# A change to a kernel

A Trainium2 kernel in raw Bass. Each change is traced through the code before it is run; then its result is given, and at the end why.

## The inputs

From the reference program:

~~~python
D_MODEL = 1024
BATCH = 1
SEQ = 256
DEPTH = 1
DEC_BATCH = 8
DEC_SEQ = 1
PAST_LEN = 2048
PAGE_SIZE = 128
D_MIX = D_MODEL
D_GMLP = D_MIX // 2
D_LRU = D_MIX - D_GMLP
GMLP_GROUPS = 4
GMLP_GROUP_DIM = D_GMLP // GMLP_GROUPS
CHUNK = 128
LRU_HEADS = 8
LRU_HEAD_DIM = D_LRU // LRU_HEADS
CONV_W = 4
LRU_C = 8.0
N_EXPERTS = 32
TOP_K = 4
D_FF_EXPERT = D_MODEL
SWIGLU_LIMIT = 7.0
SWIGLU_ALPHA = 1.702
PLE_DIM = 256
EPS = 1e-6
D_IN = 2 * D_GMLP + 2 * D_LRU
kernel_name = "hymba_gmlp_rglru_moe_decode_step"
F32 = jnp.float32
_drawn_inputs = setup_inputs
def setup_inputs(seed: int = 0) -> dict:
    key = jax.random.key(seed)
    ks = iter(jax.random.split(key, 40))
    nrm = lambda shape, s=1.0: jax.random.normal(next(ks), shape, F32) * s
    gain = lambda shape: 1.0 + nrm(shape, 0.05)
    u = jax.random.uniform(next(ks), (DEPTH, D_LRU), F32, 0.9, 0.999)
    s_root = u ** (1.0 / LRU_C)
    lam = jnp.log(s_root) - jnp.log1p(-s_root)
    return {
        "x_prompt": nrm((BATCH, SEQ, D_MODEL)),
        "x_sample": nrm((DEC_BATCH, DEC_SEQ, D_MODEL)),
        "state_conv": nrm((DEPTH, DEC_BATCH, CONV_W - 1, D_LRU)),
        "state_lru": nrm((DEPTH, DEC_BATCH, D_LRU), 0.5),
        "p_prompt": nrm((DEPTH, BATCH, SEQ, PLE_DIM)),
        "p_sample": nrm((DEPTH, DEC_BATCH, DEC_SEQ, PLE_DIM)),
        "g_mix": gain((DEPTH, D_MODEL)),
        "w_in": nrm((DEPTH, D_MODEL, D_IN), D_MODEL ** -0.5),
        "g_v": gain((DEPTH, D_GMLP)),
        "w_s": nrm((DEPTH, GMLP_GROUPS, CHUNK, CHUNK), 0.5 * CHUNK ** -0.5),
        "b_s": 1.0 + nrm((DEPTH, GMLP_GROUPS, CHUNK), 0.1),
        "conv_w": nrm((DEPTH, CONV_W, D_LRU), CONV_W ** -0.5),
        "conv_b": nrm((DEPTH, D_LRU), 0.01),
        "w_a": nrm((DEPTH, LRU_HEADS, LRU_HEAD_DIM, LRU_HEAD_DIM), LRU_HEAD_DIM ** -0.5),
        "b_a": nrm((DEPTH, LRU_HEADS, LRU_HEAD_DIM), 0.01),
        "w_x": nrm((DEPTH, LRU_HEADS, LRU_HEAD_DIM, LRU_HEAD_DIM), LRU_HEAD_DIM ** -0.5),
        "b_x": nrm((DEPTH, LRU_HEADS, LRU_HEAD_DIM), 0.01),
        "lam": lam,
        "g_oa": gain((DEPTH, D_GMLP)),
        "g_ob": gain((DEPTH, D_LRU)),
        "w_out": nrm((DEPTH, D_MIX, D_MODEL), D_MIX ** -0.5),
        "g_ffn": gain((DEPTH, D_MODEL)),
        "w_r": nrm((DEPTH, D_MODEL, N_EXPERTS), D_MODEL ** -0.5),
        "b_r": nrm((DEPTH, N_EXPERTS), 0.01),
        "w1": nrm((DEPTH, N_EXPERTS, D_MODEL, 2 * D_FF_EXPERT), D_MODEL ** -0.5),
        "b1": nrm((DEPTH, N_EXPERTS, 2 * D_FF_EXPERT), 0.01),
        "w2": nrm((DEPTH, N_EXPERTS, D_FF_EXPERT, D_MODEL), D_FF_EXPERT ** -0.5),
        "b2": nrm((DEPTH, N_EXPERTS, D_MODEL), 0.01),
        "g_ple": gain((DEPTH, D_MODEL)),
        "w_pg": nrm((DEPTH, D_MODEL, D_MODEL), D_MODEL ** -0.5),
        "b_pg": nrm((DEPTH, D_MODEL), 0.01),
        "w_pp": nrm((DEPTH, PLE_DIM, D_MODEL), PLE_DIM ** -0.5),
        "g_final": gain((D_MODEL,)),
    }
def setup_inputs(seed=0):
    import zlib
    import numpy as np
    out = dict(_drawn_inputs(seed))
    spreads = {}
    factors = {'b_a': 21.362,
     'b_x': 5.457,
     'b_r': 2.996,
     'b1': 8.0,
     'b2': 8.0,
     'g_ple': 8.0,
     'b_pg': 64.0}
    for name, (base, spread) in spreads.items():
        noise = np.random.default_rng([zlib.crc32(name.encode()), seed]).standard_normal(out[name].shape)
        drawn = base * np.exp(spread * noise) if base else spread * noise
        out[name] = __import__('jax').numpy.asarray(drawn.astype(out[name].dtype))
    for name, factor in factors.items():
        out[name] = (out[name] * factor).astype(out[name].dtype)
    return out
~~~

## The kernel

This version passes the check below. Parts that the changes do not touch are left out, as marked.

~~~python
from contextlib import ExitStack
import concourse.bass as bass
from concourse import mybir
ALU = mybir.AluOpType
ACT = mybir.ActivationFunctionType
AX = mybir.AxisListType
F32 = mybir.dt.float32
BF16 = mybir.dt.bfloat16
I32 = mybir.dt.int32
P = 128
VECTOR_ROWS = {"g_mix": (0, 8), "g_ffn": (8, 8), "g_ple": (16, 8), "conv_w": (24, 16), "conv_b": (40, 4),
               "lam": (44, 4), "b_a": (48, 4), "b_x": (52, 4), "g_oa": (56, 4), "g_ob": (60, 4)}
N_VECTOR_ROWS = 64
def decode_step(nc, a, out):
    SEQ, D = a["x_prompt"].shape[1:]
    NS = a["x_sample"].shape[0]
    DL = a["state_lru"].shape[2]
    NE, FF2 = a["w1"].shape[1], a["w1"].shape[3]
    FF = FF2 // 2
    PLE = a["w_pp"].shape[1]
    TAPS = a["conv_w"].shape[1]
    HEADS, HD = a["w_a"].shape[1], a["w_a"].shape[2]
    GROUPS = a["w_s"].shape[1]
# ... lines 24 to 27 left out
    T = SEQ + NS
    TILES = [(t, P) for t in range(SEQ // P)] + [(SEQ // P, NS)]
    NT = len(TILES)
    KD = D // P
    NB = DL // P
    HALF = 512
    assert D == 2 * HALF and FF == D and SEQ == 2 * P and GROUPS == NB and HD * 2 == P
    CAP = 64
    MAX_ROUNDS = -(-T // CAP)
    STEPS = NE * MAX_ROUNDS
    W1_SLOTS, W2_SLOTS = KD, FF // P // 2
# ... lines 39 to 45 stand in the diff
            return stack.enter_context(nc.sbuf_tensor(name, shape, dt))
        def sem(name):
            return ctx.enter_context(nc.semaphore(name))
        bank = [ctx.enter_context(nc.psum_tensor(f"bank{i}", [P, HALF], F32)) for i in range(8)]
        ring = sb("ring", [P, SLOTS, FF2])
        h = sb("h", [P, NT, D])
        hn = sb("hn", [P, NT, D])
        nT = sb("nT", [P, KD, T])
        b1_parts = sb("b1_parts", [P, FF2], BF16)
        ident = sb("ident", [P, P])
# ... lines 56 to 64 left out
        eps_col = sb("eps_col", [P, 1])
        sumsq = sb("sumsq", [P, NT])
        squares = sb("squares", [P, 2])
        rms = sb("rms", [P, NT])
        rstd = sb("rstd", [P, NT])
# ... lines 70 to 75 left out
        mix = ExitStack()
        NL = NE + TOP_K
        router_words = NT * (2 * NL + 5 * NE + NE // 2 + 8 + 2) + 8 + NT * PLE + PLE // P * T + 280 + 64
        lg = sb("lg", [P, NT, NL], stack=mix)
# ... lines 80 to 89 left out
        rounds = sb("rounds", [P, 8], stack=mix)
# ... lines 91 to 99 stand in the diff
        decay = sb("decay", [P, NB, T], stack=mix)
# ... lines 101 to 108 stand in the diff
        sums = sb("sums", [2 * NB, T], stack=mix)
# ... lines 110 to 117 left out
        wr = sb("wr", [P, KD, NE], stack=mix)
        br_row = sb("br_row", [P, NE], stack=mix)
# ... lines 120 to 125 stand in the diff
        pick = sb("pick", [P, NT, CAP], BF16, stack=moe)
        wpick = sb("wpick", [P, NT, 2 * CAP], stack=moe)
# ... lines 128 to 140 stand in the diff
        bpg = sb("bpg", [P, D], stack=moe)
        gfin = sb("gfin", [P, D], stack=moe)
        moe.close()
# ... lines 144 to 153 left out
        w_pp = ring[:, W1_SLOTS - 1, :].rearrange("p (k n) -> p k n", k=PLE // P)
# ... lines 155 to 163 left out
        router_in = sem("router_in")
# ... lines 165 to 171 left out
        stored = sem("stored")
# ... lines 173 to 177 left out
        turned = sem("turned")
# ... lines 179 to 184 stand in the diff
        rows_turned = sem("rows_turned")
        nT_dve = sem("nT_dve")
        nT_act = sem("nT_act")
# ... lines 188 to 218 left out
        yarstd_made = sem("yarstd_made")
        ya_ready = sem("ya_ready")
        b1_ready = sem("b1_ready")
# ... lines 222 to 227 left out
        picked_ready = sem("picked_ready")
# ... lines 229 to 234 stand in the diff
        moe_zeroed = sem("moe_zeroed")
# ... lines 236 to 248 left out
        wpick_turned = sem("wpick_turned")
        wpickT_ready = sem("wpickT_ready")
        y_ready = sem("y_ready")
        spread = sem("spread")
        h_added = sem("h_added")
# ... lines 254 to 258 left out
        pw_made = sem("pw_made")
        pw_ready = sem("pw_ready")
# ... lines 261 to 267 left out
        def vcol(name, k):
            return vecT[:, VECTOR_ROWS[name][0] + k:VECTOR_ROWS[name][0] + k + 1]
        def halves(n):
            return slice(n * HALF, (n + 1) * HALF)
        block = ctx.enter_context(nc.Block())
        @block.sync
        def _(sp):
            def load(dst, src, s, single_elements=False):
                sp.dma_start(dst, src, allow_slow_non_contiguous=single_elements).then_inc(s, 16)
# ... lines 277 to 283 left out
            for name, (r0, n) in VECTOR_ROWS.items():
                src = a[name][0]
                if name in ("b_a", "b_x"):
                    src = src.rearrange("(r q) j -> r (q j)", q=2)
                elif name == "conv_w":
                    src = src.rearrange("k (r j) -> (k r) j", j=P)
                else:
                    src = src.rearrange("(r j) -> r j", j=P)
# ... lines 292 to 297 left out
            for dst, name in ((wab, "w_a"), (wxb, "w_x")):
                src = a[name][0].rearrange("(b q) i j -> q i b j", q=2)
# ... lines 300 to 309 left out
            sp.wait_ge(rows_turned, KD)
# ... lines 311 to 317 left out
            def load_slot(j, e):
                if j < W1_SLOTS:
                    src = a["w1"][0][bass.ds(e, 1)][:, j * P:(j + 1) * P, :].rearrange("e p n -> p (e n)")
                    sp.dma_start(ring[:, j, :], src).then_inc(slot_in[j], 16)
                else:
                    m = j - W1_SLOTS
                    src = a["w2"][0][bass.ds(e, 1)][:, 2 * m * P:(2 * m + 2) * P, :].rearrange(
                        "e (q p) n -> p (e q) n", p=P)
                    sp.dma_start(ring[:, j, :].rearrange("p (q n) -> p q n", q=2), src).then_inc(slot_in[j], 16)
# ... lines 327 to 346 left out
            sp.wait_ge(h_added, NT)
            sp.wait_ge(stored, 16 * 6)
# ... lines 349 to 374 left out
            sp.wait_ge(stored, 16 * 12)
        @block.gpsimd
        def _(pool):
            pool_count = [0]
            def link(ins):
                pool_count[0] += 1
                ins.then_inc(pool_done, 1)
                pool.wait_ge(pool_done, pool_count[0])
# ... lines 383 to 396 left out
            link(pool.tensor_tensor(b1_rows, b1_rows, b1_parts[0:NE, :], ALU.subtract))
# ... lines 398 to 410 stand in the diff
            count = [0]
            def link(ins):
                count[0] += 1
                ins.then_inc(act_done, 1)
# ... lines 415 to 435 stand in the diff
            for blk in range(NB):
                z = bank[blk]
                act.wait_ge(z_made, blk + 1)
                act.activation(xpad[:, blk, 3:3 + SEQ], z[:, 0:SEQ], ACT.Copy).then_inc(z_taken, 1)
                act.activation(xpad[:, blk, 3 + SEQ:].rearrange("p (s k) -> p s k", k=4)[:, :, 3], z[:, SEQ:T],
                               ACT.Copy).then_inc(z_taken, 1)
            act.wait_ge(lam_abs_ready, 1)
            act.activation(lamt[:, 2, :], lamt[:, 1, :], ACT.Exp, scale=-1.0).then_inc(lam_exp_ready, 1)
            act.wait_ge(turned, 3)
            act.activation(wsT[:].rearrange("p g t -> p (g t)"), bank[7][:], ACT.Copy).then_inc(wsT_ready, 1)
# ... lines 446 to 449 left out
            def take_gate(dst, bias, first):
                for blk in range(NB):
                    act.wait_ge(gates_made, first + blk + 1)
# ... lines 453 to 468 left out
            act.activation(th[:], th[:], ACT.Sqrt).then_inc(mult_ready, 1)
# ... lines 470 to 474 left out
            act.activation(vss[:], vss[:], ACT.Sqrt, bias=eps_col[:], scale=1.0 / P).then_inc(vrms_ready, 1)
            take_gelu(yb, 2, (3,))
            act.wait_ge(news_turned, 1)
            act.activation(news_rows[:], bank[7][0:36, :], ACT.Copy).then_inc(news_taken, 1)
# ... lines 479 to 484 left out
            act.activation(sums[0:GROUPS, :], bank[4][0:GROUPS, 0:T], ACT.Sqrt, bias=eps_col[0:GROUPS, :],
                           scale=1.0 / P).then_inc(yarms_ready, 1)
# ... lines 487 to 521 stand in the diff
                    act.activation(pw[:, t, halves(m)], bank[4 + 2 * t + m][:], ACT.Copy).then_inc(pw_ready, 1)
            for m in range(2):
                act.wait_ge(pw_made, NT)
                act.activation(pw[0:NS, 2, halves(m)], bank[1][32 * m:32 * m + NS, :], ACT.Copy).then_inc(pw_ready, 1)
            act.wait_ge(steps_ready, 1)
            n = act.value_load(n_steps[0:1, 0:1], min_val=NE, max_val=STEPS)
            with act.Fori(0, n) as i:
                act.wait_ge(gmin_ready, i + 1)
                act.activation(sig[:], gmin[:], ACT.Sigmoid, scale=ALPHA).then_inc(sig_ready, 1)
                act.wait_ge(act_turned, i + 1)
                act.activation(actT[:], bank[3][:], ACT.Copy).then_inc(actT_ready, 1)
                act.wait_ge(wpick_turned, i + 2)
                act.activation(wpickT[:], bank[0][:, 0:T], ACT.Copy).then_inc(wpickT_ready, 1)
                act.wait_ge(slots_free, (i + 1) * SLOTS)
                act.activation(y[:], bank[2][:], ACT.Copy).then_inc(y_ready, 1)
            for t in range(2):
                act.wait_ge(tail_turned, 2 * t + 2)
                for c in range(4):
                    act.activation(nT[:, 4 + c, t * P:(t + 1) * P], bank[3 + 4 * t][:, c * P:(c + 1) * P],
                                   ACT.Identity, scale=vcol("g_ple", 4 + c)).then_inc(tail_nT_act, 1)
            for t, rows in TILES:
                act.wait_ge(h_added, n * (2 * NT) + NT + 2 * t + 2)
                square_rows(t, rows, y_out[:, t, :])
            root_means()
            for i, t in enumerate(GATE_ORDER):
# ... lines 547 to 557 left out
                act.activation(rms[0:rows, t:t + 1], sumsq[0:rows, t:t + 1], ACT.Sqrt, bias=eps_col[0:rows, :],
                               scale=1.0 / D).then_inc(rms_ready, 1)
        @block.vector
        def _(dve):
            count = [0]
            def link(ins):
                count[0] += 1
                ins.then_inc(dve_done, 1)
                dve.wait_ge(dve_done, count[0])
            dve.memset(eps_col[:], EPS).then_inc(zeroed, 1)
            dve.memset(sumsq[:], 1.0).then_inc(zeroed, 1)
# ... lines 569 to 574 left out
            dve.scalar_tensor_tensor(out=junk, in0=h[:, 1, :], scalar=1.0, in1=h[:, 1, :], op0=ALU.mult,
                                     op1=ALU.mult, accum_out=sumsq[:, 1:2]).then_inc(square_mid, 1)
# ... lines 577 to 586 left out
            dve.memset(pos[:], -1.0)
# ... lines 588 to 605 stand in the diff
            dve.tensor_copy(pastT[:].rearrange("p b r -> p (b r)"), bank[1][:, 0:NB * 32]).then_inc(pastT_ready, 1)
            dve.wait_ge(pastT_ready, 1)
            sam = xpad[:, :, 3 + SEQ:].rearrange("p b (s k) -> p b s k", k=4)
# ... lines 609 to 681 left out
            dve.tensor_copy(news[:, :, 3 + 3 * NS:4 + 4 * NS], rg[:, :, SEQ - 1:T]).then_inc(news_ready, 1)
# ... lines 683 to 696 left out
            dve.reciprocal(sums[:], sums[:]).then_inc(ybrstd_ready, 1)
# ... lines 698 to 701 left out
            for g in range(GROUPS):
# ... lines 703 to 705 left out
                dve.tensor_tensor(xc[:, g, :], ya[:, g, :], ya[:, g, :], ALU.mult).then_inc(yasq_ready, 1)
# ... lines 707 to 710 left out
            dve.reciprocal(sums[0:GROUPS, :], sums[0:GROUPS, :]).then_inc(yarstd_ready, 1)
            for g in range(GROUPS):
# ... lines 713 to 719 stand in the diff
                        ins = dve.tensor_tensor(h[:, t, halves(m)], bank[MIX_BANKS[t] + m][:], h[:, t, halves(m)],
                                                ALU.add)
                else:
                    for q in range(2):
                        for m in range(2):
                            r0 = 32 * (2 * q + m)
                            ins = dve.tensor_tensor(h[0:NS, 2, halves(m)], bank[MIX_BANKS[t]][r0:r0 + NS, :],
                                                    h[0:NS, 2, halves(m)], ALU.add)
# ... lines 728 to 744 stand in the diff
            for t in range(NT):
                link(dve.max(top[:, t, :], lg[:, t, :]))
            dve.tensor_scalar(negmax[:], top[:, :, TOP_K], -1.0, None, ALU.mult).then_inc(negmax_ready, 1)
            for t in range(NT):
# ... lines 749 to 754 stand in the diff
            link(dve.reciprocal(exsum[:], exsum[:]))
# ... lines 756 to 761 stand in the diff
            dve.wait_ge(places_made, 1)
# ... lines 763 to 784 left out
            def make_xgT(step):
                dve.wait_ge(gathered, step + 1)
                dve.tensor_tensor(xgT[:], bank[3][:].rearrange("p (k s) -> p k s", k=KD),
                                  g_ffn_wide, ALU.mult).then_inc(xgT_ready, 1)
            g0 = VECTOR_ROWS["g_ffn"][0]
            g_ffn_wide = vecT[:, g0:g0 + KD].unsqueeze(2).to_broadcast([P, KD, CAP])
            make_places(0)
# ... lines 792 to 800 stand in the diff
            link(dve.memset(rounds[:, 6:7], 0.0))
            link(dve.tensor_scalar(rounds[:, 1:MAX_ROUNDS], rounds[:, 1:MAX_ROUNDS], rounds[:, 0:1], None, ALU.is_lt))
# ... lines 803 to 809 stand in the diff
            for r in range(1, MAX_ROUNDS):
                make_places(r)
            make_xgT(0)
            def add_tile(t, rows, first_bank, products, added):
                dve.wait_ge(spread, products)
                dve.wait_ge(h_added, added)
                for m in range(2):
                    src = bank[first_bank + m]
                    dve.tensor_tensor(h[0:rows, t, halves(m)], src[0:rows, :], h[0:rows, t, halves(m)], ALU.add
                                      ).then_inc(h_added, 1)
            def add_samples(first_bank, products, added):
                dve.wait_ge(spread, products)
                dve.wait_ge(h_added, added)
                for m in range(2):
                    dve.tensor_tensor(h[0:NS, 2, halves(m)], bank[first_bank][32 * m:32 * m + NS, :],
                                      h[0:NS, 2, halves(m)], ALU.add).then_inc(h_added, 1)
# ... lines 826 to 843 left out
            with dve.Fori(0, n) as i:
# ... lines 845 to 853 left out
                dve.tensor_scalar(gmin[:], bank[0][:], LIMIT, None, ALU.min).then_inc(gmin_ready, 1)
                dve.wait_ge(slots_free, i * SLOTS + W1_SLOTS)
                dve.tensor_scalar(uclip[:], bank[1][:], LIMIT, -LIMIT, ALU.min, ALU.max).then_inc(uclip_ready, 1)
# ... lines 857 to 862 left out
                dve.tensor_tensor(act_sb[:], gu[:], sig[:], ALU.mult).then_inc(act_ready, 1)
# ... lines 864 to 869 left out
            turned_to_nT(0)
# ... lines 871 to 877 stand in the diff
            for i, t in enumerate(GATE_ORDER):
                rows = TILES[t][1]
                for m in range(2):
                    dve.wait_ge(plegate_made, 2 * i + m + 1)
                    src = bank[GATE_BANKS[t] + m][:] if t < 2 else bank[GATE_BANKS[t]][32 * m:32 * m + NS, :]
# ... lines 883 to 892 left out
                for m in range(2):
                    dve.wait_ge(plegate_ready, 2 * i + m + 1)
                    link(dve.tensor_tensor(gate[0:rows, t, halves(m)], gate[0:rows, t, halves(m)],
                                           pw[0:rows, t, halves(m)], ALU.mult))
                    dve.tensor_tensor(h[0:rows, t, halves(m)], gate[0:rows, t, halves(m)], h[0:rows, t, halves(m)],
                                      ALU.add).then_inc(h_final, 1)
# ... lines 899 to 905 stand in the diff
                                             scalar=rstd[0:rows, t:t + 1], in1=gfin[0:rows, halves(m)], op0=ALU.mult,
# ... lines 907 to 931 stand in the diff
            ins.then_inc(turned, 1)
            def project(b):
# ... lines 934 to 943 stand in the diff
                    wait_nT(0, k)
                    ins = pe.matmul(bank[b % 4][:, 0:T], w_in[g][:, k, blk * P:(blk + 1) * P], nT[:, k, :],
                                    start=(k == 0), stop=(k == KD - 1))
                ins.then_inc(z_made, 1)
            def gates(w, first):
                for blk in range(NB):
# ... lines 950 to 952 left out
                    elif blk == NB - 1:
                        pe.wait_ge(wsT_ready, 1)
                    pe.matmul(bank[4 + blk][:, 0:T], w[:, blk, :], xc[:, blk, :], start=True, stop=True
# ... lines 956 to 962 stand in the diff
            ins.then_inc(turned, 1)
            project(NB)
            project(NB + 1)
# ... lines 966 to 979 left out
            project(2 * NB + 3)
            pe.wait_ge(news_ready, 1)
            for blk in range(NB):
# ... lines 983 to 1001 stand in the diff
                s = bank[4 + g]
                pe.wait_ge(yb_ready, g + 1)
                pe.matmul(s[:, 0:T], ident[0:GROUPS, g:g + 1].to_broadcast([GROUPS, P]), bs_rows[:], start=True,
                          stop=False, skip_group_check=True)
                for t in range(2):
                    pe.matmul(s[:, t * P:(t + 1) * P], vt[:, t, cols], wsT[:, g, :], start=False, stop=False,
# ... lines 1008 to 1014 stand in the diff
                    ins = pe.matmul(bank[MIX_BANKS[t] + m][:], src[:, t * P:(t + 1) * P], w_out[:, k, halves(m)],
                                    start=first, stop=last)
                return ins
# ... lines 1018 to 1025 left out
                return ins
            pe.wait_ge(wout_in, 16)
# ... lines 1028 to 1039 stand in the diff
                pe.matmul(bank[4 + g][:, 0:T], ident[0:GROUPS, g:g + 1].to_broadcast([GROUPS, P]),
                          sums[0:GROUPS, :], start=True, stop=True).then_inc(yarstd_made, 1)
# ... lines 1042 to 1058 left out
            small_tile(bank[MIX_BANKS[2]], lambda k: (ya[:, k, :] if k < NB else yb[:, k - NB, :])[:, SEQ:T], w_out,
                       KD).then_inc(mixed_made, 1)
            for g in range(GROUPS):
# ... lines 1062 to 1078 stand in the diff
            def embed(t):
                for k in range(PLE // P):
                    for m in range(2):
# ... lines 1082 to 1087 stand in the diff
            for t, rows in TILES:
                for s in range(t + 1):
                    rows_s = TILES[s][1]
# ... lines 1091 to 1096 left out
            ins.then_inc(places_made, 1)
            embed(1)
            pe.wait_ge(wpick_ready, 1)
            for t, rows in TILES:
                ins = pe.transpose(bank[0][:, t * P:t * P + rows], wpick[0:rows, t, :], ident[0:rows, 0:rows])
            ins.then_inc(wpick_turned, 1)
            for k in range(PLE // P):
                for m in range(2):
                    ins = pe.matmul(bank[1][32 * m:32 * m + NS, :], pT[:, k, SEQ:T], w_pp[:, k, halves(m)],
                                    start=(k == 0), stop=(k == PLE // P - 1), skip_group_check=True)
            ins.then_inc(pw_made, 1)
            def gather(step, added=None):
                pe.wait_ge(pick_ready, step + 1)
                for k in range(KD):
                    cols = slice(k * P, (k + 1) * P)
# ... lines 1112 to 1116 left out
                    if k == KD - 1 and added is not None:
                        pe.wait_ge(h_added, added)
# ... lines 1119 to 1127 left out
            def scatter_samples(first_bank):
                for m in range(2):
                    r = slice(CAP * m, CAP * (m + 1))
                    ins = pe.matmul(bank[first_bank][32 * m:32 * m + NS, :], wpickT[r, SEQ:T], y[r, :],
# ... lines 1132 to 1138 stand in the diff
            n = pe.value_load(n_steps[0:1, 0:1], min_val=NE, max_val=STEPS)
            pe.wait_ge(pw_ready, 2 * NT)
            pe.wait_ge(b2_in, 32)
            with pe.Fori(0, n) as i:
                pe.wait_ge(b1_pick_ready, i + 1)
                pe.wait_ge(wpickT_ready, i + 1)
# ... lines 1145 to 1163 left out
                pe.wait_ge(h_added, i * 2 * NT + NT)
# ... lines 1165 to 1177 left out
                ins.then_inc(wpick_turned, 1)
# ... lines 1179 to 1191 left out
            pe.wait_ge(wpickT_ready, n + 1)
            pe.wait_ge(h_added, n * 2 * NT + NT)
# ... lines 1194 to 1200 left out
            pe.wait_ge(h_added, n * 2 * NT + NT + 2)
# ... lines 1202 to 1205 left out
            for k in range(KD):
                pe.wait_ge(wpg_in[k // 2], 16)
                if k == 1:
                    pe.wait_ge(h_added, n * 2 * NT + NT + 4)
                    turn_four(1, 0, bank[6])
                    turn_four(1, 1, bank[7])
                elif k == 3:
                    pe.wait_ge(h_added, (n + 1) * 2 * NT + NT)
# ... lines 1214 to 1240 left out
    arrays, ins, outs = {}, {}, {}
# ... lines 1242 to 1244 left out
        ins[name] = nc.dram_tensor(f"in_{name}", x.shape, mybir.dt.from_np(x.dtype), kind="ExternalInput").ap()
# ... lines 1246 to 1264 left out
~~~

## The check

Each version is built for the chip and then run in the instruction-level simulator with its race detector on. The run must end, and the outputs must be finite and agree with the reference within bounds. A version can fail by a data race, a semaphore race, a deadlock, NaN or inf, wrong values, a read of memory that it has not written, or a refusal by the build. The simulator fills memory that was never written with NaN and refuses most reads of bytes that still belong to an earlier tile.

## Change 1, to the kernel above

~~~diff
--- before.py
+++ after.py
@@ -39,7 +39,10 @@
     SLOTS = W1_SLOTS + W2_SLOTS
     MIX_ORDER, MIX_BANKS = (0, 2, 1), (0, 2, 4)
     GATE_ORDER, GATE_BANKS = (0, 2, 1), (0, 2, 4)
-    TURN_BANKS = ((4, 5, 6, 7), (5, 6, 7, 0))
+    TURN_BANKS = ((4, 5, 6, 7, 2, 3, 0, 1), (5, 6, 7, 0, 1, 4, 2, 3))
+    ACT_CHUNKS, DVE_CHUNKS = ((1, 3, 5, 7), (4, 5, 7)), ((0, 2, 4, 6), (0, 1, 2, 3, 6))
+    LOGIT_BANKS = (5, 6, 7)
+    HN_COUNT = {0: 3, 2: 4, 1: 5}
     PARTS = 3
     with ExitStack() as ctx:
         def sb(name, shape, dt=F32, stack=ctx):
@@ -91,9 +94,9 @@
         p_rows = sb("p_rows", [P, NT, PLE], stack=mix)
         pT = sb("pT", [P, PLE // P, T], stack=mix)
         sb("rest_of_early", [P, 280], stack=mix)
-        xc = sb("xc", [P, NB, T], stack=mix)
         yb = sb("yb", [P, NB, T], stack=mix)
         ya = sb("ya", [P, NB, T], stack=mix)
+        xc = sb("xc", [P, NB, T], stack=mix)
         ug = sb("ug", [P, NB, T], stack=mix)
         rg = sb("rg", [P, NB, T], stack=mix)
         ig = sb("ig", [P, NB, T], stack=mix)
@@ -101,8 +104,8 @@
         th = sb("th", [P, NB, T], stack=mix)
         vt = sb("vt", [P, NT, DL], stack=mix)
         vss = sb("vss", [P, NT, GROUPS], stack=mix)
-        ws = sb("ws", [P, GROUPS, P], stack=mix)
-        wsT = sb("wsT", [P, GROUPS, P], stack=mix)
+        ws_both = sb("ws_both", [P, 2, GROUPS, P], stack=mix)
+        ws, wsT = ws_both[:, 0], ws_both[:, 1]
         w00 = sb("w00", [P, GROUPS], stack=mix)
         w00_diag = sb("w00_diag", [P, GROUPS, NS], stack=mix)
         bs_rows = sb("bs_rows", [GROUPS, T], stack=mix)
@@ -120,6 +123,14 @@
         mix.close()
         moe = ExitStack()
         sb("under_router", [P, router_words], stack=moe)
+        split1 = ExitStack()
+        rest1 = sb("rest1", [P, D], stack=split1)
+        split1.close()
+        gmin = sb("gmin", [P, HALF], stack=moe)
+        uclip = sb("uclip", [P, HALF], stack=moe)
+        sig = sb("sig", [P, HALF], stack=moe)
+        gu = sb("gu", [P, HALF], stack=moe)
+        sb("rest_of_ya", [P, 2 * NB * T - 4 * HALF], stack=moe)
         x_parts = sb("x_parts", [P, PARTS, 2, D], BF16, stack=moe)
         xs_parts = sb("xs_parts", [P, D], BF16, stack=moe)
         xs_mid = sb("xs_mid", [NS, D], BF16, stack=moe)
@@ -128,13 +139,10 @@
         wpickT = sb("wpickT", [P, T], stack=moe)
         b1_pick = sb("b1_pick", [P, CAP], BF16, stack=moe)
         xgT = sb("xgT", [P, KD, CAP], stack=moe)
-        split = ExitStack()
-        rest = sb("rest", [P, 2, D], stack=split)
-        split.close()
-        gmin = sb("gmin", [P, HALF], stack=moe)
-        uclip = sb("uclip", [P, HALF], stack=moe)
-        sig = sb("sig", [P, HALF], stack=moe)
-        gu = sb("gu", [P, HALF], stack=moe)
+        split0 = ExitStack()
+        rest0 = sb("rest0", [P, D], stack=split0)
+        split0.close()
+        rest = (rest0, rest1)
         act_sb = sb("act_sb", [P, HALF], stack=moe)
         actT = sb("actT", [P, HALF], stack=moe)
         pw = sb("pw", [P, NT, D], stack=moe)
@@ -179,6 +187,8 @@
         vecT_ready = sem("vecT_ready")
         pastT_ready = sem("pastT_ready")
         wsT_ready = sem("wsT_ready")
+        rstd_ready = sem("rstd_ready")
+        hn_act = sem("hn_act")
         square_mid = sem("square_mid")
         rms_ready = sem("rms_ready")
         hn_ready = sem("hn_ready")
@@ -229,6 +239,7 @@
         places_made = sem("places_made")
         steps_ready = sem("steps_ready")
         parts_h = sem("parts_h")
+        xs_h = sem("xs_h")
         parts_r = sem("parts_r")
         parts_ready = sem("parts_ready")
         xs_low_ready = sem("xs_low_ready")
@@ -398,13 +409,13 @@
             link(pool.tensor_copy(b1_mid, b1_rows))
             pool.tensor_copy(b1_parts[NE:2 * NE, :], b1_mid)
             pool.tensor_tensor(b1_parts[2 * NE:3 * NE, :], b1_rows, b1_mid, ALU.subtract).then_inc(b1_ready, 1)
+            pool.wait_ge(stored, 16 * 6)
             for t in range(2):
-                pool.wait_ge(parts_h, t + 1)
-                pool.tensor_tensor(rest[:, t, :], hn[:, t, :], x_parts[:, 0, t, :], ALU.subtract
+                pool.wait_ge(parts_h, 2 * t + 1)
+                pool.tensor_tensor(rest[t][:], hn[:, t, :], x_parts[:, 0, t, :], ALU.subtract
                                    ).then_inc(parts_r, 1)
-            for t in range(2):
-                pool.wait_ge(parts_h, 3 + t + 1)
-                pool.tensor_tensor(x_parts[:, 2, t, :], rest[:, t, :], x_parts[:, 1, t, :], ALU.subtract
+                pool.wait_ge(parts_h, 2 * t + 2)
+                pool.tensor_tensor(x_parts[:, 2, t, :], rest[t][:], x_parts[:, 1, t, :], ALU.subtract
                                    ).then_inc(parts_ready, 1)
         @block.scalar
         def _(act):
@@ -415,21 +426,26 @@
                 act.wait_ge(act_done, count[0])
             def square_rows(t, rows, junk):
                 link(act.activation(junk[0:rows, :], h[0:rows, t, :], ACT.Square, accum_out=sumsq[0:rows, t:t + 1]))
-            def root_means():
-                act.activation(rms[:], sumsq[:], ACT.Sqrt, bias=eps_col[:], scale=1.0 / D).then_inc(rms_ready, 1)
+            def root_means(first=0, last=NT, step=1):
+                tiles = slice(first, last, step)
+                act.activation(rms[:, tiles], sumsq[:, tiles], ACT.Sqrt, bias=eps_col[:], scale=1.0 / D
+                               ).then_inc(rms_ready, 1)
             def take_nT(stage, gain, banks):
-                for k in range(1, KD, 2):
+                for k in ACT_CHUNKS[stage]:
                     act.wait_ge(rows_turned, stage * KD + k + 1)
-                    act.activation(nT[:, k, :], bank[banks[k % 4]][:, 0:T], ACT.Identity,
+                    act.activation(nT[:, k, :], bank[banks[k]][:, 0:T], ACT.Identity,
                                    scale=vcol(gain, k)).then_inc(nT_act, 1)
             junk0 = ug[:].rearrange("p b t -> p (b t)")[:, 0:D]
-            junk1 = th[:].rearrange("p b t -> p (b t)")[:, 0:D]
+            junk1 = ws_both[:].rearrange("p q g t -> p (q g t)")
             act.wait_ge(zeroed, 2)
+            link(act.activation(rms[0:1, 0:1], eps_col[0:1, :], ACT.Sqrt))
             for t, rows in (TILES[0], TILES[2]):
                 act.wait_ge(x_in[t], 16)
                 square_rows(t, rows, junk0)
             act.wait_ge(square_mid, 1)
             root_means()
+            act.wait_ge(rstd_ready, 1)
+            act.activation(hn[:, 1, :], h[:, 1, :], ACT.Copy, scale=rstd[:, 1:2]).then_inc(hn_act, 1)
             act.wait_ge(vecT_ready, 1)
             take_nT(0, "g_mix", TURN_BANKS[0])
             act.wait_ge(zeroed, 5)
@@ -487,35 +503,37 @@
             for k in range(PLE // P):
                 act.wait_ge(p_turned, k + 1)
                 act.activation(pT[:, k, :], bank[2 + k][:, 0:T], ACT.Copy).then_inc(pT_ready, 1)
-            act.wait_ge(yarstd_made, GROUPS)
+            act.wait_ge(stored, 16 * 6)
             for i, t in enumerate(MIX_ORDER[:2]):
                 act.wait_ge(h_added, i + 1)
                 square_rows(t, TILES[t][1], junk1)
-            take_nT(1, "g_ffn", TURN_BANKS[1])
-            square_rows(MIX_ORDER[2], P, junk1)
-            root_means()
-            act.wait_ge(b1_ready, 1)
+            root_means(0, NT, 2)
             def high_part(t, rows):
-                act.wait_ge(hn_ready, NT + t + 1)
+                act.wait_ge(hn_ready, HN_COUNT[t])
                 act.activation(x_parts[0:rows, 0, t, :] if t < 2 else xs_parts[0:rows, :], hn[0:rows, t, :], ACT.Copy
-                               ).then_inc(parts_h, 1)
+                               ).then_inc(parts_h if t < 2 else xs_h, 1)
+            def middle_part(t):
+                act.wait_ge(parts_r, t + 1)
+                act.activation(x_parts[:, 1, t, :], rest[t][:], ACT.Copy).then_inc(parts_h, 1)
             act.wait_ge(moe_zeroed, 1)
             high_part(0, P)
+            act.wait_ge(h_added, NT)
+            square_rows(1, P, junk1)
+            root_means(1, 2)
+            take_nT(1, "g_ffn", TURN_BANKS[1])
+            middle_part(0)
             high_part(1, P)
-            high_part(2, NS)
             act.wait_ge(negmax_ready, 1)
             for t in range(NT):
                 act.activation(ex[:, t, :], lg[:, t, 0:NE], ACT.Exp, bias=negmax[:, t:t + 1]).then_inc(ex_ready, 1)
-            for t in range(2):
-                act.wait_ge(parts_r, t + 1)
-                act.activation(x_parts[:, 1, t, :], rest[:, t, :], ACT.Copy).then_inc(parts_h, 1)
+            high_part(2, NS)
+            middle_part(1)
             act.wait_ge(xs_low_ready, 1)
-            act.activation(xs_mid[:], hn[0:NS, 2, :], ACT.Copy).then_inc(parts_h, 1)
-            act.wait_ge(parts_h, 6)
-            act.activation(xs_parts[32:32 + NS, :], xs_mid[:], ACT.Copy).then_inc(parts_h, 1)
+            act.activation(xs_mid[:], hn[0:NS, 2, :], ACT.Copy).then_inc(xs_h, 1)
+            act.wait_ge(xs_h, 2)
+            act.activation(xs_parts[32:32 + NS, :], xs_mid[:], ACT.Copy).then_inc(xs_h, 1)
             act.wait_ge(wpick_turned, 1)
             act.activation(wpickT[:], bank[0][:, 0:T], ACT.Copy).then_inc(wpickT_ready, 1)
-            act.wait_ge(stored, 16 * 6)
             for t in range(2):
                 for m in range(2):
                     act.wait_ge(pw_made, t + 1)
@@ -588,18 +606,20 @@
             link(dve.memset(share[:], 0.0))
             dve.wait_ge(turned, 1)
             dve.tensor_copy(vecT[:], bank[0][:, 0:N_VECTOR_ROWS]).then_inc(vecT_ready, 1)
-            def norm_rows():
-                for t, rows in TILES:
+            def norm_rows(tiles):
+                for t in tiles:
+                    rows = TILES[t][1]
                     dve.tensor_scalar(hn[0:rows, t, :], h[0:rows, t, :], rstd[0:rows, t:t + 1], None, ALU.mult
                                       ).then_inc(hn_ready, 1)
             def take_nT(stage, gain, banks):
-                for k in range(0, KD, 2):
+                for k in DVE_CHUNKS[stage]:
                     dve.wait_ge(rows_turned, stage * KD + k + 1)
-                    dve.tensor_scalar(nT[:, k, :], bank[banks[k % 4]][:, 0:T], vcol(gain, k), None, ALU.mult
+                    dve.tensor_scalar(nT[:, k, :], bank[banks[k]][:, 0:T], vcol(gain, k), None, ALU.mult
                                       ).then_inc(nT_dve, 1)
             dve.wait_ge(rms_ready, 1)
-            link(dve.reciprocal(rstd[:], rms[:]))
-            norm_rows()
+            dve.reciprocal(rstd[:], rms[:]).then_inc(rstd_ready, 1)
+            dve.wait_ge(rstd_ready, 1)
+            norm_rows((0, 2))
             dve.wait_ge(vecT_ready, 1)
             take_nT(0, "g_mix", TURN_BANKS[0])
             dve.wait_ge(turned, 2)
@@ -713,7 +733,14 @@
                 dve.wait_ge(yarstd_made, g + 1)
                 dve.scalar_tensor_tensor(out=ya[:, g, :], in0=ya[:, g, :], scalar=vcol("g_oa", g),
                                          in1=bank[4 + g][:, 0:T], op0=ALU.mult, op1=ALU.mult).then_inc(ya_ready, 1)
+            dve.memset(xs_parts[:], 0.0).then_inc(moe_zeroed, 1)
+            dve.memset(wpick[:], 0.0)
             for i, t in enumerate(MIX_ORDER):
+                if i == 2:
+                    dve.wait_ge(rms_ready, 2)
+                    link(dve.reciprocal(rstd[:, 0:NT:2], rms[:, 0:NT:2]))
+                    dve.wait_ge(b1_ready, 1)
+                    norm_rows((0, 2))
                 dve.wait_ge(mixed_made, i + 1)
                 if t < 2:
                     for m in range(2):
@@ -728,17 +755,13 @@
                             if q == 0:
                                 link(ins)
                 ins.then_inc(h_added, 1)
-            dve.memset(xs_parts[:], 0.0).then_inc(moe_zeroed, 1)
-            dve.memset(wpick[:], 0.0)
             take_nT(1, "g_ffn", TURN_BANKS[1])
-            dve.wait_ge(rms_ready, 2)
-            link(dve.reciprocal(rstd[:], rms[:]))
-            dve.wait_ge(b1_ready, 1)
-            norm_rows()
+            dve.wait_ge(rms_ready, 3)
+            link(dve.reciprocal(rstd[:, 1:2], rms[:, 1:2]))
             dve.wait_ge(logits_made, 1)
             dve.wait_ge(router_in, 32)
             for t, rows in TILES:
-                ins = dve.scalar_tensor_tensor(out=lg[0:rows, t, 0:NE], in0=bank[1 + t][0:rows, 0:NE],
+                ins = dve.scalar_tensor_tensor(out=lg[0:rows, t, 0:NE], in0=bank[LOGIT_BANKS[t]][0:rows, 0:NE],
                                                scalar=rstd[0:rows, t:t + 1], in1=br_row[0:rows, :], op0=ALU.mult,
                                                op1=ALU.add)
             link(ins)
@@ -749,6 +772,7 @@
                 link(dve.match_replace(left[:, t, :], top[:, t, :], lg[:, t, :], -3.0e38))
             link(dve.tensor_tensor(picked[:], left[:, :, 0:NE], lg[:, :, 0:NE], ALU.is_lt))
             dve.tensor_copy(picked_b[:], picked[:]).then_inc(picked_ready, 1)
+            norm_rows((1,))
             dve.wait_ge(ex_ready, NT)
             link(dve.tensor_tensor(cw[:], ex[:], picked[:], ALU.mult))
             link(dve.tensor_reduce(exsum[:], cw[:], AX.X, ALU.add))
@@ -756,6 +780,9 @@
             for t in range(NT):
                 ins = dve.tensor_scalar(cw[:, t, :], cw[:, t, :], exsum[:, t:t + 1], None, ALU.mult)
             link(ins)
+            dve.wait_ge(xs_h, 1)
+            dve.tensor_tensor(hn[0:NS, 2, :], hn[0:NS, 2, :], xs_parts[0:NS, :], ALU.subtract
+                              ).then_inc(xs_low_ready, 1)
             for m in range(2):
                 ins = dve.tensor_copy(wpick[:, :, CAP * m:CAP * m + NE], cw[:])
             ins.then_inc(wpick_ready, 1)
@@ -792,9 +819,6 @@
             dve.wait_ge(consts, 3)
             make_pick(0)
             make_b1_pick(0)
-            dve.wait_ge(parts_h, 3)
-            dve.tensor_tensor(hn[0:NS, 2, :], hn[0:NS, 2, :], xs_parts[0:NS, :], ALU.subtract
-                              ).then_inc(xs_low_ready, 1)
             link(dve.tensor_reduce(rounds[:, 0:1], bank[2][:, 3 * NE:4 * NE], AX.X, ALU.max))
             for r in range(1, MAX_ROUNDS):
                 dve.memset(rounds[:, r:r + 1], float(CAP * r))
@@ -803,7 +827,7 @@
             link(dve.tensor_reduce(rounds[:, 6:7], rounds[:, 1:MAX_ROUNDS], AX.X, ALU.add))
             dve.tensor_scalar(n_steps[:, 0:1], rounds[:, 6:7], float(NE), float(NE), ALU.mult, ALU.add)
             dve.tensor_scalar(n_steps[:, 1:2], rounds[:, 6:7], float(NE), None, ALU.mult).then_inc(steps_ready, 1)
-            dve.wait_ge(parts_h, 6)
+            dve.wait_ge(xs_h, 3)
             dve.wait_ge(xs_low_ready, 1)
             dve.tensor_tensor(xs_parts[64:64 + NS, :], hn[0:NS, 2, :], xs_mid[:], ALU.subtract
                               ).then_inc(xs_low_ready, 1)
@@ -871,7 +895,7 @@
             add_tile(1, P, 6, n * NT + 2, n * 2 * NT + NT + 2)
             add_samples(4, n * NT + 3, n * 2 * NT + NT + 4)
             turned_to_nT(1)
-            dve.wait_ge(rms_ready, 3)
+            dve.wait_ge(rms_ready, 4)
             link(dve.reciprocal(rstd[:], rms[:]))
             dve.wait_ge(rows_in, 32)
             dve.wait_ge(pw_ready, 2 * NT)
@@ -899,7 +923,7 @@
                 dve.wait_ge(squares_ready, 2 * i + 2)
                 dve.tensor_tensor(sumsq[0:rows, t:t + 1], squares[0:rows, 0:1], squares[0:rows, 1:2], ALU.add
                                   ).then_inc(sumsq_ready, 1)
-                dve.wait_ge(rms_ready, 3 + i + 1)
+                dve.wait_ge(rms_ready, 4 + i + 1)
                 link(dve.reciprocal(rstd[0:rows, t:t + 1], rms[0:rows, t:t + 1]))
                 for m in range(2):
                     dve.scalar_tensor_tensor(out=y_out[0:rows, t, halves(m)], in0=h[0:rows, t, halves(m)],
@@ -907,25 +931,30 @@
                                              op1=ALU.mult).then_inc(y_final, 1)
         @block.tensor
         def _(pe):
-            def turn_tile(src, k, t, rows, banks):
-                return pe.transpose(bank[banks[k % 4]][:, t * P:t * P + rows], src[0:rows, t, k * P:(k + 1) * P],
-                                    ident[0:rows, 0:rows])
-            def turn_chunk(src, stage, k, tiles):
-                if k >= 4:
-                    pe.wait_ge(nT_act if k % 2 else nT_dve, stage * (KD // 2) + (k - 4) // 2 + 1)
+            def turn(src, stage, k, tiles):
                 for t in tiles:
-                    ins = turn_tile(src, k, t, TILES[t][1], TURN_BANKS[stage])
-                ins.then_inc(rows_turned, 1)
+                    rows = TILES[t][1]
+                    ins = pe.transpose(bank[TURN_BANKS[stage][k]][:, t * P:t * P + rows],
+                                       src[0:rows, t, k * P:(k + 1) * P], ident[0:rows, 0:rows])
+                return ins
             def wait_nT(stage, k):
-                pe.wait_ge(nT_act if k % 2 else nT_dve, stage * (KD // 2) + k // 2 + 1)
+                if k in ACT_CHUNKS[stage]:
+                    pe.wait_ge(nT_act, len(ACT_CHUNKS[0]) * stage + ACT_CHUNKS[stage].index(k) + 1)
+                else:
+                    pe.wait_ge(nT_dve, len(DVE_CHUNKS[0]) * stage + DVE_CHUNKS[stage].index(k) + 1)
             pe.wait_ge(consts, 1)
             pe.wait_ge(vec_in, 16 * len(VECTOR_ROWS))
             pe.transpose(bank[0][:, 0:N_VECTOR_ROWS], vrows[:], ident[0:N_VECTOR_ROWS, 0:N_VECTOR_ROWS]
                          ).then_inc(turned, 1)
-            pe.wait_ge(hn_ready, NT)
+            pe.wait_ge(hn_ready, 2)
+            for k in range(4):
+                turn(hn, 0, k, (0, 2))
+            pe.wait_ge(hn_act, 1)
+            pe.wait_ge(vecT_ready, 1)
             for k in range(KD):
-                turn_chunk(hn, 0, k, range(NT))
+                turn(hn, 0, k, (1,) if k < 4 else range(NT)).then_inc(rows_turned, 1)
             pe.wait_ge(past_in, 32)
+            wait_nT(0, TURN_BANKS[0].index(1))
             for blk in range(NB):
                 ins = pe.transpose(bank[1][:, blk * 32:(blk + 1) * 32], past[:, blk * P:(blk + 1) * P],
                                    ident[0:32, 0:32])
@@ -934,10 +963,10 @@
                 g, blk = b // NB, b % NB
                 if b >= 4:
                     pe.wait_ge(z_taken, 2 * (b - 3))
-                elif b == 0:
-                    pe.wait_ge(vecT_ready, 1)
                 elif b == 1:
                     pe.wait_ge(pastT_ready, 1)
+                if b < 4:
+                    wait_nT(0, TURN_BANKS[0].index(b))
                 for k in range(KD):
                     if blk == 0 and k % (KD // 2) == 0 and k // (KD // 2) < len(win_in[g]):
                         pe.wait_ge(win_in[g][k // (KD // 2)], 16)
@@ -956,7 +985,6 @@
                               ).then_inc(gates_made, 1)
             for b in range(NB):
                 project(b)
-            pe.wait_ge(nT_act, KD // 2)
             pe.wait_ge(consts, 3 + GROUPS)
             for g in range(GROUPS):
                 ins = pe.transpose(bank[7][:, g * P:(g + 1) * P], ws[:, g, :], ident[:])
@@ -983,19 +1011,20 @@
                 ins = pe.transpose(bank[7][0:36, blk * P:(blk + 1) * P], news[:, blk, :], ident[:])
             ins.then_inc(news_turned, 1)
             project(3 * NB)
+            project(3 * NB + 1)
             pe.wait_ge(ybsq_ready, 1)
             pe.wait_ge(news_taken, 1)
             for blk in range(NB):
                 ins = pe.matmul(bank[7][0:2 * NB, 0:T], head_sum[:, blk, :], ig[:, blk, :], start=(blk == 0),
                                 stop=(blk == NB - 1))
             ins.then_inc(ybss_made, 1)
-            project(3 * NB + 1)
+            project(3 * NB + 2)
             pe.wait_ge(ybrstd_ready, 1)
             pe.wait_ge(vt_ready, NT)
             for blk in range(NB):
                 pe.matmul(bank[4 + blk][:, 0:T],
                           head_back[:, blk * P:(blk + 1) * P], sums[:], start=True, stop=True).then_inc(ybrstd_made, 1)
-            project(3 * NB + 2)
+            project(3 * NB + 3)
             pe.wait_ge(bs_ready, 1)
             for g in range(GROUPS):
                 cols = slice(g * P, (g + 1) * P)
@@ -1008,7 +1037,6 @@
                               skip_group_check=True)
                 pe.matmul(s[:, SEQ:T], vt[0:NS, 2, cols], w00_diag[0:NS, g, :], start=False, stop=True,
                           skip_group_check=True).then_inc(s_made, 1)
-            project(3 * NB + 3)
             def mixed(t, k, first, last):
                 src = ya[:, k, :] if k < NB else yb[:, k - NB, :]
                 for m in range(2):
@@ -1028,12 +1056,12 @@
             pe.wait_ge(z_taken, 2 * (3 * NB + 2))
             mixed(0, NB, True, False)
             mixed(0, NB + 1, False, False)
+            mixed(0, NB + 2, False, False)
             pe.wait_ge(yasq_ready, GROUPS)
             for g in range(GROUPS):
                 ins = pe.matmul(bank[4][0:GROUPS, 0:T], group_sum[:, g, :], xc[:, g, :], start=(g == 0),
                                 stop=(g == GROUPS - 1))
             ins.then_inc(yass_made, 1)
-            mixed(0, NB + 2, False, False)
             mixed(0, NB + 3, False, False)
             pe.wait_ge(yarstd_ready, 1)
             for g in range(GROUPS):
@@ -1062,17 +1090,19 @@
                 ins = mixed(1, g, False, g == GROUPS - 1)
             ins.then_inc(mixed_made, 1)
             pe.wait_ge(h_added, 2)
-            for k in range(4):
-                for t in MIX_ORDER[:2]:
-                    turn_tile(h, k, t, TILES[t][1], TURN_BANKS[1])
+            for k in range(6):
+                turn(h, 1, k, MIX_ORDER[:2])
             pe.wait_ge(h_added, NT)
             for k in range(KD):
-                turn_chunk(h, 1, k, MIX_ORDER[2:] if k < 4 else MIX_ORDER)
+                turn(h, 1, k, MIX_ORDER[2:] if k < 6 else MIX_ORDER).then_inc(rows_turned, 1)
             pe.wait_ge(router_in, 32)
             for k in range(KD):
                 wait_nT(1, k)
+                if k == 0:
+                    for b in LOGIT_BANKS:
+                        wait_nT(1, TURN_BANKS[1].index(b))
                 for t, rows in TILES:
-                    ins = pe.matmul(bank[1 + t][0:rows, 0:NE], nT[:, k, t * P:t * P + rows], wr[:, k, :],
+                    ins = pe.matmul(bank[LOGIT_BANKS[t]][0:rows, 0:NE], nT[:, k, t * P:t * P + rows], wr[:, k, :],
                                     start=(k == 0), stop=(k == KD - 1))
             ins.then_inc(logits_made, 1)
             pe.wait_ge(wpp_in, 16)
@@ -1082,6 +1112,8 @@
                         ins = pe.matmul(bank[4 + 2 * t + m][:], pT[:, k, t * P:(t + 1) * P], w_pp[:, k, halves(m)],
                                         start=(k == 0), stop=(k == PLE // P - 1))
                 ins.then_inc(pw_made, 1)
+            wait_nT(1, KD - 1)
+            wait_nT(1, KD - 2)
             embed(0)
             pe.wait_ge(picked_ready, 1)
             pe.wait_ge(consts, 2)
@@ -1132,7 +1164,8 @@
                                     start=True, stop=True)
                 ins.then_inc(spread, 1)
             pe.wait_ge(parts_ready, 2)
-            pe.wait_ge(parts_h, 7)
+            pe.wait_ge(parts_h, 4)
+            pe.wait_ge(xs_h, 3)
             pe.wait_ge(xs_low_ready, 2)
             gather(0)
             pe.wait_ge(steps_ready, 1)
~~~

### Trace

1. Hunks in order.
 - Constants: `TURN_BANKS` becomes 8 entries per stage; `ACT_CHUNKS`, `DVE_CHUNKS`, `LOGIT_BANKS = (5, 6, 7)`, `HN_COUNT` are new.
 - SBUF: `xc` moves behind `ya`; `ws`/`wsT` become halves of `ws_both`; `rest` splits into `rest1` (under `gmin`, `uclip`) and `rest0` (under `act_sb`, `actT`).
 - Semaphores: `rstd_ready`, `hn_act`, `xs_h`.
 - GpSimd: waits `stored`, then interleaves the splits per tile.
 - ScalarE: new `root_means` slices, `take_nT`, `hn` tile 1, order of parts.
 - VectorE: `norm_rows(tiles)`, early memsets, logits from `LOGIT_BANKS`, `rms_ready` counts, `xs_low_ready` moved.
 - TensorE: `turn`, `wait_nT`, projection waits, reordered `project`/`mixed`, pre-turn of 6 chunks, logit banks, two waits before `embed(0)`, gather waits.

2. Stage 0 banks. Chunks 0..7 use banks 4,5,6,7,2,3,0,1. Does chunk 6 overwrite the vector rows in bank 0? Only chunks 0..3 (banks 4..7) are turned before `pe.wait_ge(vecT_ready, 1)`. The `past` transposes in bank 1 wait for `wait_nT(0, 7)`, ScalarE's fourth count. `project(0..3)` waits for chunks 6, 7, 4, 5, the occupants of banks 0..3. Gates and the `ws` transposes in banks 4..7 come after `project`, whose k loop runs `wait_nT` for all eight chunks. Closed.

3. Counts. `hn_ready`: stage 0 gives 2 (tiles 0, 2), and tile 1 is `hn_act` 1. Stage 1 gives 3 for tile 0, 4 for tile 2, 5 for tile 1, matching `HN_COUNT`. `rms_ready`: 1, then 2 for tiles 0 and 2, 3 for tile 1, 4 in the tail, then 5, 6, 7 against `4 + i + 1`. `nT_act` is 4 then 7; `nT_dve` is 4 then 9; `wait_nT(1, 6)` asks for 4+4+1 = 9, and `wait_nT(1, 7)` for 4+2+1 = 7. All agree.

4. Split order. `parts_h` goes high 0, middle 0, high 1, middle 1 = 1..4. GpSimd waits 1, 2, 3, 4, and ScalarE waits `parts_r` 1 and 2. `xs_h` is 1 (high 2), 2 (`xs_mid`), 3. VectorE's wait for `xs_h` 1 follows `ex_ready`, which ScalarE gives before `high_part(2)`. `high_part(1)` needs `hn_ready` 5, which VectorE gives after `picked_ready` and before its wait for `ex_ready`. No cycle appears. `stored` at 96 is now needed before the third add; its stores are in lines left out, so that point is not settled from the print.

5. SBUF overlays, in words from the end of `router_words`, taking that total as the start of `yb`: `yb` 0–1056, `ya` 1056–2112, `xc` 2112–3168, `ug` to 4224, `rg` to 5280, `ig` to 6336, `decay` to 7392, `th` to 8448, `vt` to 9984. New side: `gmin`..`gu` plus `rest_of_ya` fill 0–2112, and `x_parts` fills 2112–5184. Does `high_part(0)` hurt tile 1's mixing, which still reads `ya`? `x_parts` starts past `ya`; `xc` was last read for `yass_made`, which precedes `yarstd_ready`. `rest1` lies in `yb` and is written after `parts_h` 3, hence after `hn_ready` 5, hence after `h_added` NT. `xs_parts` (5184–5696) lies on `rg` and `ig`; TensorE's read of `ig` ended before `ybrstd_ready`. `rest0` (7496–8520) lies on `th` and `vt`, which are finished by then. Net growth behind `xgT` is 2112 − 2048 = 64 words, which is small. Closed as far as the print goes.

6. Stage 1 turns. `MIX_BANKS` is indexed by t: tile 0 in banks 0–1, tile 1 in 2–3, tile 2 in 4. After `h_added` 2, banks 0, 1 and 4 are evacuated. Chunks 0..5 go to banks 5,6,7,0,1,4 and avoid 2–3; chunks 6 and 7 go to 2 and 3 after `pe.wait_ge(h_added, NT)`. Banks 5..7 held the broadcasts that VectorE read for `ya_ready`, before its adds. Closed.

7. Logits. Before the first matmul, `for b in LOGIT_BANKS: wait_nT(1, TURN_BANKS[1].index(b))` waits for chunks 0, 1, 2, so banks 5, 6, 7 are free to write. Tile 0's logits are in bank 5, tile 1's in 6, tile 2's in 7, and `logits_made` is raised at the end of the loop.

8. Who reads them, and who writes those banks next? VectorE, after `dve.wait_ge(rms_ready, 3)`, a linked reciprocal, `dve.wait_ge(logits_made, 1)` and `dve.wait_ge(router_in, 32)`, reads `bank[LOGIT_BANKS[t]][0:rows, 0:NE]`. For t = 0 that is bank 5, columns 0..31, partitions 0..127.
 TensorE, right after the matmul that raises `logits_made`, does `pe.wait_ge(wpp_in, 16)`, `wait_nT(1, KD - 1)`, `wait_nT(1, KD - 2)`, then `embed(0)`. Its output is `bank[4 + 2 * t + m][:]`: bank 4 for m = 0 and bank 5 for m = 1, all 512 columns, with `start=(k == 0)`.

9. Is anything between them a wait for VectorE's logit read? Both `wait_nT` calls name `nT_act` 7 and `nT_dve` 9, which the logit loop itself waited for; they guard `nT` chunks in banks 2 and 3, not the logits. `wpp_in` is the load of `w_pp`, not a signal from the logit read; its issue conditions are left out, but no printed line ties it to that read. The body of `embed` holds only matmuls and `pw_made`. The first VectorE signal after the logit read that TensorE waits for is `picked_ready`, and that wait stands after `embed(0)`. It protects `embed(1)` in banks 6 and 7, so only tile 0's logits are exposed.
 With the former banks 1, 2, 3 for the logits, `embed(0)` in 4 and 5 could not touch them. That separation is lost.

10. Consequence. The second matmul of `embed(0)` writes bank 5 from column 0 over all 128 partitions, while the VectorE read of the same bytes waits only for `logits_made`, raised a moment earlier on TensorE. Neither is ordered before the other. The Trainium skill's PSUM page says that two engines on one bank and quadrant at once raise `PSUM_COLLISION` and that the bank must be guarded by a semaphore. If the read comes late, tile 0's logits have been replaced by the embedding product, so routing would be wrong too, but the unordered pair itself is met first.

11. Remaining places. `embed(0)` in bank 4: chunk 5, read by ScalarE, was waited for at k = 5 of the logit loop. The gather waits `parts_h` 4 and `xs_h` 3 match the totals of step 4, and `xs_low_ready` 2 matches its two increments on VectorE. The extra early `Sqrt` into `rms[0:1, 0:1]` is linked before `root_means` rewrites it.

12. Weighing. The counts and stage banks close. The one fault visible in full is bank 5, written by `embed(0)` without waiting for the VectorE read of tile 0's logits. It holds on every schedule as an unordered pair, so the race detector should report it before values are compared. The forecast is a data race on PSUM; the main residue is an unseen condition on `wpp_in`.

Verdict before the run: it fails with a data race (chance of passing: 5 in 100).

### Result

The version failed with a data race.

~~~text
PsumBankConflict: PSUM bank conflict (core 0): DVE READ(bank5) and the earlier PE WRITE(bank5) both use PSUM bank 5, partitions 0-31, and nothing orders them: the earlier instruction is PE instruction #323 and engine DVE is only synchronized with PE instructions through #319.
Prior Instruction I-1849 :  PE Matmult out=[dt.float32@bank5_set:[[512, 128], [1, 512]]] in=[dt.float32@ring_set+15872:[[24576, 128], [1, 512]], dt.float32@pT_set+264:[[528, 128], [1, 128]]] start_tensor_calc=False stop_tensor_calc=True tile_size=(128, 128) tile_position=(0, 0)  update:S[pw_made]++1
Current Instruction I-988 : DVE TensorScalarPtr wait:S[router_in]>=32 out=[dt.float32@lg_set:[[108, 128], [1, 32]]] in=[dt.float32@bank5_set:[[512, 128], [1, 32]], dt.float32@rstd_set:[[3, 128], [1, 1]], dt.float32@br_row_set:[[32, 128], [1, 32]]] op0=AluOpType.mult reverse0=False op1=AluOpType.add reverse1=False apply_transpose=False is_tensor_scalar_addr=False is_scalar_tensor_tensor=True is_tensor_tensor_scan=False negate_second_output=False 
~~~

## Trying a fix

Steps 8 to 10 found this fault. The message pairs the I-1849 matmul of `embed(0)`, raising `pw_made`, with VectorE's tile 0 logit read I-988 in bank 5, synchronized only through PE #319, before #323. Tile 0 needs a bank outside 4 and 5; bank 0 stays unwritten until `wpick_ready`.

~~~diff
--- before.py
+++ after.py
@@ -42,5 +42,5 @@
     TURN_BANKS = ((4, 5, 6, 7, 2, 3, 0, 1), (5, 6, 7, 0, 1, 4, 2, 3))
     ACT_CHUNKS, DVE_CHUNKS = ((1, 3, 5, 7), (4, 5, 7)), ((0, 2, 4, 6), (0, 1, 2, 3, 6))
-    LOGIT_BANKS = (5, 6, 7)
+    LOGIT_BANKS = (0, 6, 7)
     HN_COUNT = {0: 3, 2: 4, 1: 5}
     PARTS = 3
~~~

Bank 0 holds chunk 3, so the existing `LOGIT_BANKS` loop waits for `nT_dve` 8 before the first logit matmul. All chunks are already turned, so that adds no cycle. The printed next writer of bank 0 is the `wpick` transpose behind `wpick_ready`, after the read; banks 6 and 7 stay behind `picked_ready`. The residue is a left-out use of bank 0 or a later hidden fault in the reordered splits and overlays; passing is likely. Chance of passing: 85 in 100.

The patched version passed the check.

The pass shows that the check finds no failure once tile 0's logits are out of bank 5; the patched version was not run on a chip. The patch cures the fault, leaves `embed(0)` ahead of `picked_ready`, and gives up bank 5 for tile 0's logits. Its first logit matmul now waits for chunk 3 too. "Bank 0 stays unwritten until `wpick_ready`" is too wide: chunk 3 is turned there before the logits. "Tile 0 needs a bank outside 4 and 5" holds only while `embed(0)` stays unordered with the read: the wait for `picked_ready`, placed before `embed(0)`, would order the pair with the logits still in bank 5. The forecast leaves left-out uses of bank 0 open.

## Why change 1 failed

The rule that decides the case comes from the Trainium skill's PSUM page: two engines on one bank and quadrant need a semaphore between them. Before the change separate banks were the protection, since the logits lay in 1, 2 and 3 and `embed(0)` wrote 4 and 5. A chip could be harmed: that page reports colliding reads returning wrong data, and a late read gets the embedding product.

The trace in hindsight. The forecast was right, and steps 8 to 10 decided it. The message names the last of the four matmuls of `embed(0)`; step 10 took the second, which writes the same bank.

Step 4 left `stored` at 96 open, and steps 9 and 12 left the unseen condition of `wpp_in`. The message shows that the latter orders nothing here, and the patched version, which keeps the `stored` waits, shows that they do not deadlock in the simulator. The trace named no second fault, and the run of the patched version found none.

To carry over. When a change moves a PSUM result to another bank, list every later access to the same bank and quadrant by an engine other than the reader, and check that semaphores order each of them with the read. For a later write, the wait may name the reader's own signal or any signal that is raised only once the read has completed, such as that of a later compute instruction on the reader's engine; a wait for an earlier occupant of some bank does not serve.
